# A change to a kernel

A Trainium2 kernel in Tile for eight cores. Each change is traced through the code before it is run; then its result is given, and at the end why.

## The inputs

From the reference program:

~~~python
D_MODEL = 1024
BATCH = 1
SEQ = 256
DEPTH = 2
DEC_BATCH = 1
DEC_SEQ = 512
PAST_LEN = 128
EPS = 1e-6
NEG_INF = -1e30
Q_BLOCK = 128
CONV_CH = 256
CONV_WIDTH = 31
SGU_CH = 256
SGU_GROUPS = 4
SGU_CHUNK = 128
MLA_HEADS = 4
MLA_Q_RANK = 256
MLA_KV_RANK = 128
MLA_NOPE = 64
MLA_ROPE = 32
MLA_V = 64
MLA_THETA = 10000.0
DIL_GROUPS = ((128, 1), (512, 4), (2048, 16))
N_DIL = 3
DIL_HEADS = 4
DIL_HEAD_DIM = 64
ROPE_THETA = 500000.0
ROPE_DIMS = DIL_HEAD_DIM // 4
N_BRANCH = 4
D_FF = 2816
FFN_CONV_WIDTH = 3
N_A = 2 * CONV_CH
N_B = 2 * SGU_CH
N_C = MLA_Q_RANK + MLA_KV_RANK + MLA_ROPE
N_D = 3 * N_DIL * DIL_HEADS * DIL_HEAD_DIM
N_G = N_BRANCH * D_MODEL
N_IN = N_A + N_B + N_C + N_D + N_G
IN_SPLITS = (N_A, N_A + N_B, N_A + N_B + N_C, N_A + N_B + N_C + N_D)
kernel_name = 'hybrid_gated_encoder'
~~~

The reference program's inputs, by name, type and shape, before any split over the cores:

~~~text
x_prompt: bfloat16 [1, 256, 1024]
x_sample: bfloat16 [1, 512, 1024]
attn_norm: bfloat16 [2, 1024]
w_in: bfloat16 [2, 1024, 7840]
conv_w: bfloat16 [2, 31, 256]
conv_b: bfloat16 [2, 256]
conv_ln_g: bfloat16 [2, 256]
conv_ln_b: bfloat16 [2, 256]
conv_w_o: bfloat16 [2, 256, 1024]
sgu_ln_g: bfloat16 [2, 256]
sgu_ln_b: bfloat16 [2, 256]
sgu_w_s: bfloat16 [2, 4, 128, 128]
sgu_b_s: bfloat16 [2, 4, 128]
sgu_w_o: bfloat16 [2, 256, 1024]
mla_g_cq: bfloat16 [2, 256]
mla_g_ckv: bfloat16 [2, 128]
mla_w_uq: bfloat16 [2, 256, 384]
mla_w_ukv: bfloat16 [2, 128, 512]
mla_g_qn: bfloat16 [2, 96]
mla_g_kn: bfloat16 [2, 96]
mla_w_o: bfloat16 [2, 256, 1024]
dil_g_qn: bfloat16 [2, 64]
dil_g_kn: bfloat16 [2, 64]
dil_w_o: bfloat16 [2, 256, 1024]
w_out: bfloat16 [2, 1024, 1024]
ffn_norm: bfloat16 [2, 1024]
ffn_w_up: bfloat16 [2, 1024, 5632]
ffn_conv_w: bfloat16 [2, 3, 5632]
ffn_conv_b: bfloat16 [2, 5632]
ffn_w_down: bfloat16 [2, 2816, 1024]
~~~

## The kernel

This version passes the check below. Parts that the changes do not touch are left out, as marked.

~~~python
import math
import numpy as np
from concourse import bass, mybir
F32 = mybir.dt.float32
F16 = mybir.dt.float16
BF = mybir.dt.bfloat16
AF = mybir.ActivationFunctionType
OP = mybir.AluOpType
AX = mybir.AxisListType.X
RG = [list(range(8))]
EPS = 1e-6
ALL = ("core_a", "core_b", "hbm")
DBG = False
def input_shard_spec():
    return {
        "x_prompt": (None, ALL, None),
        "x_sample": (None, ALL, None),
        "conv_w": (None, None, ALL),
        "conv_b": (None, ALL),
        "sgu_w_s": (None, ("core_a", "core_b"), None, None),
        "sgu_b_s": (None, ("core_a", "core_b"), None),
        "ffn_w_down": (None, ALL, None),
    }
def _tables():
    perm = np.zeros((96, 96), np.float32)
    for s in range(2):
# ... lines 27 to 33 left out
    c16[:96, 128:] = perm
    def rope(seq, dims, theta):
        inv = np.exp(np.float32(-math.log(theta)) * np.arange(0, dims, 2, dtype=np.float32) / np.float32(dims)).astype(np.float32)
        ang = (np.arange(seq, dtype=np.float32)[:, None] * inv[None, :]).astype(np.float32)
        return np.cos(ang).astype(np.float32), np.sin(ang).astype(np.float32)
# ... lines 39 to 45 left out
    mk = np.zeros((2, 128, 1792), np.float32)
# ... lines 47 to 66 left out
def kernel(tc, ins, outs):
    nc = tc.nc
    V, A, G, T = nc.vector, nc.scalar, nc.gpsimd, nc.tensor
# ... lines 70 to 75 left out
    def dbg(name, ap):
        if DBG:
            d = nc.dram_tensor("dbg_" + name, list(ap.shape), ap.dtype)
            nc.sync.dma_start(out=d[tuple(slice(None) for _ in ap.shape)], in_=ap)
    pp = tc.sbuf_pool(name="pp", bufs=1)
    ps = tc.psum_pool(name="ps", bufs=8)
    with pp as pp, ps as ps:
        def bank(p, shape, dt=F32):
            return ps.tile([p] + list(shape), dt, tag="bk", name="bk", bufs=6)
        def gbank(p, shape, dt=F32):
            return ps.tile([p] + list(shape), dt, tag="gk", name="gk", bufs=2)
        chain = []
        SYNC = mybir.DependencyInfo(mybir.DependencyClass.Sync, mybir.DependencyReason.DATA)
        NOSYNC = mybir.DependencyInfo(mybir.DependencyClass.NoSync, mybir.DependencyReason.DATA)
        def ins_of(i):
            return i.ins if hasattr(i, "ins") else i
        def order(i, prev):
            tc.add_manual_dep(ins_of(i), ins_of(prev).name, NOSYNC, reason="issue order")
        def wdma(out, in_, after=None):
            i = ins_of(nc.sync.dma_start(out=out, in_=in_))
            if len(chain) >= 3:
                tc.add_manual_dep(i, chain[-3], SYNC, reason="paced weight stream")
            if after is not None:
                tc.add_manual_dep(i, ins_of(after).name, SYNC, reason="weights follow the exchange")
            chain.append(i.name)
        def a2a(recv, send, stream, pat="R p S f -> S p R f", rep=False):
            with tc.collective(replica_groups=RG, shared_outs=[recv], sems=1, stream=stream) as cc:
                (sem,) = cc.sems
                kw = {"repeat" if rep else "rearrange": pat}
                inc = cc.remote_dma_broadcast_einops(recv, send, remote_sem=sem, **kw)
                cc.wait_inc(sem, inc, acquire=[recv])
        x = pp.tile([96, 1024], F32, name="x")
        xin = pp.tile([96, 1024], BF, name="xin")
        nc.sync.dma_start(out=xin[0:64, :], in_=ins["x_sample"][0, :, :])
        nc.sync.dma_start(out=xin[64:96, :], in_=ins["x_prompt"][0, :, :])
        c16 = pp.tile([128, 224], F16, name="c16")
        nc.scalar.dma_start(out=c16[:], in_=c16_d[:, :])
        vr = pp.tile([40, 128], BF, name="vr")
        o = 0
        for nm, w in (("attn_norm", 8), ("ffn_norm", 8), ("mla_g_cq", 2), ("mla_g_ckv", 1)):
            nc.scalar.dma_start(out=vr[o : o + 2 * w, :], in_=ins[nm][:, :].rearrange("l (r k) -> (l r) k", k=128))
            o += 2 * w
        BW = 1472
        brow = pp.tile([1, 2, BW], BF, name="brow", tag="wg", bufs=3)
        o = 0
        for nm, w in (("sgu_ln_g", 256), ("sgu_ln_b", 256), ("conv_ln_g", 256), ("conv_ln_b", 256),
                      ("mla_g_qn", 96), ("mla_g_kn", 96), ("dil_g_qn", 64), ("dil_g_kn", 64), ("sgu_b_s", 128)):
# ... lines 123 to 126 left out
        cv = pp.tile([32, 2, 32], BF, name="cv")
        nc.gpsimd.dma_start(out=cv[0:31, :, :], in_=ins["conv_w"][:, :, :].rearrange("l k c -> k l c"))
        nc.gpsimd.dma_start(out=cv[31:32, :, :], in_=ins["conv_b"][:, :].unsqueeze(0))
        wsr = pp.tile([128, 2, 128], BF, name="wsr", tag="wg", bufs=3)
        nc.gpsimd.dma_start(out=wsr[:], in_=ins["sgu_w_s"][:, 0, :, :].rearrange("l t s -> t l s"))
        id16, pm16 = c16[:, 0:128], c16[0:96, 128:224]
        c32 = pp.tile([128, 224], F32, name="c32")
# ... lines 134 to 136 left out
        idb = pp.tile([128, 128], BF, name="idb")
        V.tensor_copy(idb[:], id16)
        ones = pp.tile([1, 128], BF, name="ones")
        G.memset(ones[:], 1.0)
        mhalf = pp.tile([128, 8], F32, name="mhalf")
        G.memset(mhalf[:], -0.5)
        nb = pp.tile([32, 828], F16, name="nb")
        G.memset(nb[:], 0.0)
        vt = pp.tile([128, 40], F32, name="vt")
# ... lines 146 to 148 left out
        def small(l):
            d = {"g1": vt[:, 8 * l : 8 * l + 8], "g2": vt[:, 16 + 8 * l : 24 + 8 * l]}
            gc = pp.tile([128, 3], F32, name="gc%d" % l)
# ... lines 152 to 154 left out
            bc = pp.tile([96, 1024], BF, name="bc%d" % l)
            bcast = []
            for a in range(0, BW, 512):
# ... lines 158 to 164 left out
                else:
                    mg = pp.tile([96, 2, 96], F32, name="mg%d" % l)
                    A.mul(mg[:, 0, :], pb[0:96, 0:96], float(96 ** -0.5))
                    A.copy(mg[:, 1, :], pb[0:96, 96:192])
                    dg = pp.tile([96, 2, 64], F32, name="dg%d" % l)
                    A.mul(dg[:, 0, :], pb[0:96, 192:256], 0.125)
                    A.copy(dg[:, 1, :], pb[0:96, 256:320])
                    bs = pp.tile([32, 128], BF, name="bs%d" % l)
# ... lines 173 to 177 left out
            cw = pp.tile([128, 32], F32, name="cw%d" % l)
# ... lines 179 to 186 left out
            wT = pp.tile([96, 4, 128], BF, name="wT%d" % l)
# ... lines 188 to 195 left out
            fw = pp.tile([128, 6, 4], F32, name="fw%d" % l)
# ... lines 197 to 201 left out
        def diag(l):
            dgm = pp.tile([128, 31, 128], F16, name="dgm")
            G.tensor_tensor(dgm[:], id16.unsqueeze(1).to_broadcast([128, 31, 128]), sms[l]["cw"][:, 0:31].unsqueeze(2).to_broadcast([128, 31, 128]), OP.mult)
            return dgm
        def wview(ap):
            return ap.rearrange("(kt p) n -> p kt n", p=128)
        wi = ins["w_in"]
        def load_wc(l):
            wc = pp.tile([128, 8, 416], BF, name="wc")
            for k in range(2):
                wdma(wc[:, 4 * k : 4 * k + 4, :], wview(wi[l, 512 * k : 512 * k + 512, 1024:1440]))
            wq = pp.tile([128, 2, 384], BF, name="wq")
            wdma(wq[:], wview(ins["mla_w_uq"][l, :, :]))
            wkv = pp.tile([128, 512], BF, name="wkv")
            wdma(wkv[:], ins["mla_w_ukv"][l, :, :])
            return dict(wc=wc, wq=wq, wkv=wkv)
        def load_wd(l, after=None):
            wd = pp.tile([128, 8, 2304], BF, name="big", tag="big")
            for cb in range(5):
                c0, w = 512 * cb, 512 if cb < 4 else 256
                for k in range(2):
                    wdma(wd[:, 4 * k : 4 * k + 4, c0 : c0 + w], wview(wi[l, 512 * k : 512 * k + 512, 1440 + c0 : 1440 + c0 + w]), after)
            return wd
        def load_wab(l):
            wab = pp.tile([128, 8, 1024], BF, name="wab")
            for b in range(2):
                for k in range(2):
                    wdma(wab[:, 4 * k : 4 * k + 4, 512 * b : 512 * b + 512], wview(wi[l, 512 * k : 512 * k + 512, 512 * b : 512 * b + 512]))
            return wab
        def load_g(l, b, after=None):
            wg = pp.tile([128, 8, 512], BF, name="wg", tag="wg", bufs=3)
            for k in range(2):
                wdma(wg[:, 4 * k : 4 * k + 4, :], wview(wi[l, 512 * k : 512 * k + 512, 3744 + 512 * b : 4256 + 512 * b]), after)
            return wg
        def load_o(l):
            t = pp.tile([128, 2, 8, 1024], BF, name="big2", tag="big")
            wo, wout = t[:, 0], t[:, 1]
            wdma(wo[:, 0:2, :], wview(ins["conv_w_o"][l, :, :]))
            wdma(wo[:, 2:4, :], wview(ins["sgu_w_o"][l, :, :]))
            wdma(wo[0:64, 4:8, :], ins["mla_w_o"][l, :, :].rearrange("(h p) n -> p h n", p=64))
            wdma(wo[64:128, 4:8, :], ins["dil_w_o"][l, :, :].rearrange("(h p) n -> p h n", p=64))
            return wo, wout
        def load_out(l, wout):
            for k in range(4):
                wdma(wout[:, 2 * k : 2 * k + 2, :], wview(ins["w_out"][l, 256 * k : 256 * k + 256, :]))
        def load_f(l):
            up = pp.tile([128, 8, 2, 352], BF, name="up")
            for hh in range(2):
                wdma(up[:, :, hh, :], wview(ins["ffn_w_up"][l, :, bass.ds(pid * 352 + 2816 * hh, 352)]))
            dn = pp.tile([128, 3, 1024], BF, name="dn")
            wdma(dn[:, 0:2, :], wview(ins["ffn_w_down"][l, 0:256, :]))
            wdma(dn[0:96, 2, :], ins["ffn_w_down"][l, 256:352, :])
            return up, dn
        def rstd(pool, ms, n, p=96):
            t = pool.tile([128, 8], F32, name="rs_t")
            V.tensor_scalar(t[0:p, 0:n], ms, EPS, None, OP.add)
            r = pool.tile([128, 8], F32, name="rs_r")
            G.tensor_tensor(r[0:p, 0:n], t[0:p, 0:n], mhalf[0:p, 0:n], OP.pow)
            return r
        def newton(pool, ms, n, p=96):
            I32 = mybir.dt.int32
            xx = pool.tile([96, n], F32, name="nt_x")
            V.tensor_scalar(xx[:], ms, EPS, None, OP.add)
            y = pool.tile([96, n], F32, name="nt_y")
            V.tensor_scalar(y[:].bitcast(I32), xx[:].bitcast(I32), 1, -1, OP.logical_shift_right, OP.bitwise_xor)
            V.tensor_tensor(y[:].bitcast(I32), y[:].bitcast(I32), magic[:, 0:n], OP.add)
            a = pool.tile([96, n], F32, name="nt_a")
            for _ in range(3):
                V.tensor_tensor(a[:], y[:], y[:], OP.mult)
                V.scalar_tensor_tensor(a[:], a[:], -0.5, xx[:], OP.mult, OP.mult)
                V.scalar_tensor_tensor(y[:], a[:], 1.5, y[:], OP.add, OP.mult)
            return y
        magic = pp.tile([96, 32], mybir.dt.int32, name="magic")
        V.memset(magic[:], 0x5F3759DF + 1)
        rt = pp.tile([96, 96], F32, name="rt")
        nc.sync.dma_start(out=rt[:], in_=rt_d[bass.ds(pid, 1), :, :].rearrange("o p f -> (o p) f"))
        mk = pp.tile([128, 1792], BF, name="mk")
        w1 = load_wc(0)
        fr = pp.tile([4, 2, 2, 352], BF, name="fr", tag="wg", bufs=3)
        for hh in range(2):
# ... lines 282 to 288 left out
        for l in range(2):
# ... lines 290 to 292 left out
            with tc.sbuf_pool(name="pa%d" % l, bufs=1) as pa:
                X1r = pa.tile([96, 8, WX1], F16, name="X1r")
                X2r = pa.tile([128, 8, 384], F16, name="X2r")
                X3r = pa.tile([96, 8, 128], F16, name="X3r")
                X4r = pa.tile([64, 8, 96], F16, name="X4r")
                X5r = pa.tile([128, 8, 48], F16, name="X5r")
                gt = pa.tile([96, 4096], F16, name="gt")
                hT = pa.tile([128, 8, 96], F16, name="hT")
                u16 = pa.tile([96, 256], F16, name="u16")
                with tc.sbuf_pool(name="p1%d" % l, bufs=1) as p1:
                    X1s = p1.tile([96, 8, WX1], F16, name="X1s")
                    X2s = p1.tile([128, 8, 384], F16, name="X2s")
                    X3s = p1.tile([96, 8, 128], F16, name="X3s")
                    junk = p1.tile([96, 1024], BF, name="junk")
                    ms = p1.tile([96, 1], F32, name="ms")
                    A.activation(junk[:], x[:], AF.Square, scale=1.0 / 32.0, accum_out=ms[:])
                    r = newton(p1, ms[:], 1)
                    g1 = vt[:, 8 * l : 8 * l + 8]
                    if hp:
                        hTl = p1.tile([128, 8, 96], F16, name="hTl")
                        xn = p1.tile([96, 1024], F32, name="xn")
                        V.tensor_scalar(xn[:], x[:], r[0:96, 0:1], None, OP.mult)
                        for hh in range(2):
                            pt = bank(128, [4, 96])
# ... lines 317 to 319 left out
                            tmp = p1.tile([128, 4, 96], F32, name="tmp")
# ... lines 321 to 323 left out
                    else:
                        xn = p1.tile([96, 1024], F16, name="xn")
# ... lines 326 to 344 left out
                    if True:
                        if True:
                            ms2 = p1.tile([96, 2], F32, name="ms2")
                            A.activation(junk[:, 0:256], zc[:, 0:256], AF.Square, scale=1.0 / 16.0, accum_out=ms2[:, 0:1])
                            A.activation(junk[:, 256:384], zc[:, 256:384], AF.Square, scale=float(128 ** -0.5), accum_out=ms2[:, 1:2])
                            r2 = rstd(p1, ms2[:], 2)
                            cn = p1.tile([96, 384], F32, name="cn")
                            V.tensor_scalar(cn[:, 0:256], zc[:, 0:256], r2[0:96, 0:1], None, OP.mult)
                            V.tensor_scalar(cn[:, 256:384], zc[:, 256:384], r2[0:96, 1:2], None, OP.mult)
                            mskr = p1.tile([96, 1], F32, name="mskr")
                            A.activation(junk[:, 384:416], zc[:, 384:416], AF.Square, scale=float(96 ** -0.5), accum_out=mskr[:])
                            kr = p1.tile([96, 32], F32, name="kr")
                            V.tensor_tensor(kr[:], zc[:, 384:416], sm["mg"][:, 1, 64:96], OP.mult)
                            pt = bank(128, [3, 96])
                            for k in range(3):
                                T.transpose(pt[:, k, :], cn[:, 128 * k : 128 * k + 128], id32[0:96, 0:96])
                            chi = p1.tile([128, 3, 96], F16, name="chi")
                            gb = sm["gc"][:].unsqueeze(2).to_broadcast([128, 3, 96])
                            cl = []
                            if hp:
                                tmp = p1.tile([128, 3, 96], F32, name="tmp")
                                V.tensor_tensor(tmp[:], pt[:], gb, OP.mult)
                                A.copy(chi[:], tmp[:])
                                clo = p1.tile([128, 3, 96], F16, name="clo")
# ... lines 369 to 378 left out
                            for ci, c_ in enumerate(cl):
                                T.matmul(pkv[:], lhsT=c_[:, 2, :], rhs=w1["wkv"][:], start=ci == 0, stop=ci == len(cl) - 1)
                    pq4 = pq[:].rearrange("p (h d) -> p h d", h=4)
                    pkv4 = pkv[:].rearrange("p (h d) -> p h d", h=4)
                    sqm = p1.tile([96, 4, 160], F32, name="sqm")
                    A.activation(sqm[:, :, 0:96], pq4, AF.Square, scale=float(96 ** -0.5))
                    A.activation(sqm[:, :, 96:160], pkv4[:, :, 0:64], AF.Square, scale=float(96 ** -0.5))
                    qk = p1.tile([96, 8, 96], F32, name="qk")
                    V.tensor_tensor(qk[:, 0:4, :], pq4, sm["mg"][:, 0, :].unsqueeze(1).to_broadcast([96, 4, 96]), OP.mult)
                    V.tensor_tensor(qk[:, 4:8, 0:64], pkv4[:, :, 0:64], sm["mg"][:, 1, 0:64].unsqueeze(1).to_broadcast([96, 4, 64]), OP.mult)
                    msm = p1.tile([96, 8], F32, name="msm")
                    V.tensor_reduce(msm[:, 0:4], sqm[:, :, 0:96], AX, OP.add)
                    V.tensor_reduce(msm[:, 4:8], sqm[:, :, 96:160], AX, OP.add)
                    V.tensor_scalar(msm[:, 4:8], msm[:, 4:8], mskr[:], None, OP.add)
                    t1 = p1.tile([96, 5, 32], F32, name="t1")
                    t2 = p1.tile([96, 5, 32], F32, name="t2")
# ... lines 395 to 402 left out
                    qo = qk if hp else p1.tile([96, 8, 96], F16, name="qk16")
# ... lines 404 to 407 left out
                    if hp:
                        for e in range(2):
# ... lines 410 to 416 left out
                            else:
                                hi = X1s[:, :, 96:192].rearrange("p (h s) w -> p h s w", s=2)
                                lo = X1s[:, :, 192:288].rearrange("p (h s) w -> p h s w", s=2)
                                src = pt[:].unsqueeze(2).to_broadcast([96, 4, 2, 96])
                            A.copy(hi, src)
                            V.tensor_tensor(lo, src, hi, OP.subtract)
                    else:
                        pt = bank(96, [8, 96], F16)
                        for h in range(8):
                            T.transpose(pt[:, h, :], qo[:, h, :], pm16)
                        V.tensor_copy(X1s[:, :, 0:48], pt[:, 0:4, :].rearrange("p h (s w) -> p (h s) w", s=2))
                        A.copy(X1s[:, :, 48:144].rearrange("p (h s) w -> p h s w", s=2), pt[:, 4:8, :].unsqueeze(2).to_broadcast([96, 4, 2, 96]))
                    a2a(X1r[:], X1s[:], "s1")
                    dbg("X1r%d" % l, X1r[:])
                    wd = w1["wd"]
                    slot = [0, 1, 4, 5, 3, 2]
                    v16 = p1.tile([96, 4, 4, 64], F16, name="v16")
                    A.copy(v16[:, :, 1, :], pkv4[:, :, 64:128])
                    msd = p1.tile([96, 24], F32, name="msd")
                    qd = p1.tile([96, 4, 6, 64], F16, name="qd")
                    for cb in range(5):
                        w = 512 if cb < 4 else 256
                        z = bank(96, [512])
                        for kt in range(8):
                            zd_last = T.matmul(z[:, 0:w], lhsT=hT[:, kt, :], rhs=wd[:, kt, 512 * cb : 512 * cb + w], start=kt == 0, stop=kt == 7)
                        if cb < 3:
                            sqd = p1.tile([96, 8, 64], F32, name="sqd", bufs=2)
                            A.activation(sqd[:], z[:].rearrange("p (h d) -> p h d", h=8), AF.Square, scale=0.125)
                            for e in range(2):
                                t = 2 * cb + e
# ... lines 447 to 456 left out
                    d1 = p1.tile([96, 24, 16], F32, name="d1")
                    d2 = p1.tile([96, 24, 16], F32, name="d2")
# ... lines 459 to 466 left out
                    X2q = X2s[:].rearrange("p (h s) w -> p h s w", s=2)
                    def half(off, rows, src_fn, eng):
                        pt = bank(128, [4, 96], F16)
                        for h in range(4):
                            T.transpose(pt[0:rows, h, :], src_fn(h), pm16)
                        dst, src = X2s[0:rows, :, off : off + 48], pt[0:rows, :, :].rearrange("p h (s w) -> p (h s) w", s=2)
                        if eng is V:
                            V.tensor_copy(dst, src)
                        else:
                            A.copy(dst, src)
                    def full(off, rows, src_fn, eng):
                        pt = bank(128, [4, 96], F16)
                        for h in range(4):
                            T.transpose(pt[0:rows, h, :], src_fn(h), pm16)
                        dst, src = X2q[0:rows, :, :, off : off + 96], pt[0:rows, :, :].unsqueeze(2).to_broadcast([rows, 4, 2, 96])
                        if eng is V:
                            V.tensor_copy(dst, src)
                        else:
                            A.copy(dst, src)
# ... lines 486 to 491 left out
                    G.memset(X2s[64:128, :, 96:240], 0.0)
                    a2a(X2r[:], X2s[:], "s2")
                    dbg("X2r%d" % l, X2r[:])
                    za = gbank(96, [512])
                    zb = gbank(96, [512])
                    for z, o in ((za, 0), (zb, 512)):
                        for kt in range(8):
                            zb_last = T.matmul(z[:], lhsT=hT[:, kt, :], rhs=w1["wab"][:, kt, o : o + 512], start=kt == 0, stop=kt == 7)
                            if kt == 0:
                                order(zb_last, zd_last)
                    vg = p1.tile([96, 256], F32, name="vg")
                    A.activation(vg[:], zb[:, 256:512], AF.Gelu_apprx_tanh)
                    A.activation(u16[:], zb[:, 0:256], AF.Gelu_apprx_tanh)
                    th = p1.tile([96, 256], F32, name="th")
                    A.activation(th[:], za[:, 256:512], AF.Tanh, scale=0.5)
                    hc = p1.tile([96, 256], F16, name="hc")
                    V.scalar_tensor_tensor(hc[:], th[:], 1.0, za[:, 0:256], OP.add, OP.mult)
                    st = p1.tile([96, 6], F32, name="st")
                    V.bn_stats(st[:], vg[:])
                    mv = p1.tile([96, 2], F32, name="mv")
# ... lines 512 to 517 left out
                    for s in range(8):
                        T.transpose(pt[:, s, :], hc[:, 32 * s : 32 * s + 32], id16[0:96, 0:96])
                    A.copy(X3s[0:32, :, 0:96], pt[:])
                    G.memset(X3s[32:64, :, 0:96], 0.0)
                    G.memset(X3s[64:96, :, 0:96], 0.0)
                    a2a(X3r[:], X3s[:], "s3")
                    dbg("X3r%d" % l, X3r[:])
                def gate(b, prev):
                    z = gbank(96, [512])
                    for kt in range(8):
                        i = T.matmul(z[:], lhsT=hT[:, kt, :], rhs=wgs[b][:, kt, :], start=kt == 0, stop=kt == 7)
                        if kt == 0:
                            order(i, prev)
                    A.activation(gt[:, 512 * b : 512 * b + 512], z[:], AF.Tanh, scale=0.5)
                for b in range(3):
                    gate(b, zb_last)
                with tc.sbuf_pool(name="p2%d" % l, bufs=1) as p2:
                    X4s = p2.tile([64, 8, 96], F16, name="X4s")
                    X5s = p2.tile([128, 8, 48], F16, name="X5s")
                    V.tensor_copy(nb[:, 15:527].rearrange("p (r w) -> p r w", r=8), X3r[0:32, :, 0:64])
                    V.tensor_copy(nb[:, 557:813].rearrange("p (r w) -> p r w", r=8), X3r[0:32, :, 64:96])
                    cin = p2.tile([128, 3, 94], F16, name="cin")
# ... lines 540 to 566 left out
                    VF = p2.tile([128, 6, 128], F16, name="VF")
                    VH = p2.tile([128, 3, 128], F16, name="VH")
                    pvf = bank(128, [6, 128], F16)
                    cfull = X2r[:, :, 240:336].rearrange("p r (s w) -> p r s w", s=2)
                    vfc = p2.tile([128, 768], F16, name="vfc")
                    V.tensor_copy(vfc[:, 0:512].rearrange("p (r s w) -> p r s w", r=8, s=2), cfull[:, :, :, 0:32])
                    V.tensor_copy(vfc[:, 512:768].rearrange("p (r s w) -> p r s w", r=8, s=2), cfull[:, :, :, 32:48])
                    vhc = p2.tile([128, 3, 128], F16, name="vhc")
                    G.tensor_copy(vhc[:].rearrange("p t (r i) -> p t r i", r=8), X2r[:, :, 336:384].rearrange("p r (t i) -> p t r i", t=3))
                    qA = p2.tile([128, 3, 128], F16, name="qA")
                    got2 = V.tensor_copy(qA[:].rearrange("p t (r i) -> p t r i", r=8), X2r[:, :, 0:48].rearrange("p r (t i) -> p t r i", t=3))
                    qE = p2.tile([64, 3, 128], F16, name="qE")
                    G.tensor_copy(qE[:].rearrange("p t (r i) -> p t r i", r=8), X2r[0:64, :, 96:144].rearrange("p r (t i) -> p t r i", t=3))
                    nhl = 2 if hp else 1
                    qM = p2.tile([96, nhl, 3, 128], F16, name="qM")
                    for e in range(nhl):
# ... lines 583 to 592 left out
                    nm = p2.tile([128, 3, 4], F32, name="nm")
                    ls = p2.tile([128, 3, 4], F32, name="ls")
                    oraw = []
                    for t in range(3):
# ... lines 597 to 600 left out
                        ko = 96 if hp else 48
                        def keys(buf, rows, off):
                            return buf[rows, :, off : off + 96].rearrange("p r (s w) -> p r s w", s=2)[:, :, :, w0:w1_]
                        row96 = slice(0, 96)
                        if hp:
                            terms = [(0, 96), (1, 96), (0, 192)]
                        else:
                            terms = [(0, 48)]
                        for i, (qo, ko) in enumerate(terms):
                            T.matmul(sM[:, 0:nk], lhsT=qM[:, qo, t, :], rhs=keys(X1r, row96, ko), start=i == 0, stop=i == len(terms) - 1)
                        s0_ = bank(128, [512])
                        mo = [0, 512, 1024][t]
                        T.matmul(s0_[:, 0:nk], lhsT=idb[:], rhs=mk[:, mo : mo + nk], start=True, stop=False)
                        T.matmul(s0_[:, 0:nk], lhsT=qA[0:64, t, :], rhs=keys(X2r, slice(0, 64), 144), start=False, stop=True)
                        sG1 = bank(128, [128])
                        sG2 = bank(128, [128])
                        mo = 1280 if t < 2 else 1536
                        T.matmul(sG1[:], lhsT=idb[:], rhs=mk[:, mo : mo + 128], start=True, stop=False)
                        T.matmul(sG1[:], lhsT=qA[64:128, t, :], rhs=X2r[64:128, :, 48 + 16 * t : 64 + 16 * t], start=False, stop=True)
                        T.matmul(sG2[:], lhsT=idb[:], rhs=mk[:, mo + 128 : mo + 256], start=True, stop=False)
                        T.matmul(sG2[:], lhsT=qE[:, t, :], rhs=X2r[0:64, :, 48 + 16 * t : 64 + 16 * t], start=False, stop=True)
                        V.tensor_reduce(nm[:, t, 0:1], sM[:, 0:nk], AX, OP.max, negate=True)
                        V.tensor_reduce(nm[:, t, 1:2], s0_[:, 0:nk], AX, OP.max, negate=True)
                        V.tensor_reduce(nm[:, t, 2:3], sG1[:], AX, OP.max, negate=True)
                        V.tensor_reduce(nm[:, t, 3:4], sG2[:], AX, OP.max, negate=True)
                        P = p2.tile([128, 1280], F16, name="P", bufs=2)
                        A.activation(P[:, 0:nk], sM[:, 0:nk], AF.Exp, bias=nm[:, t, 0:1], accum_out=ls[:, t, 0:1])
                        A.activation(P[:, nk : 2 * nk], s0_[:, 0:nk], AF.Exp, bias=nm[:, t, 1:2], accum_out=ls[:, t, 1:2])
                        A.activation(P[:, 2 * nk : 2 * nk + 128], sG1[:], AF.Exp, bias=nm[:, t, 2:3], accum_out=ls[:, t, 2:3])
                        A.activation(P[:, 2 * nk + 128 : 2 * nk + 256], sG2[:], AF.Exp, bias=nm[:, t, 3:4], accum_out=ls[:, t, 3:4])
                        nch = nk // 128
                        tot = 2 * nch + 2
                        PT = p2.tile([128, 10, 128], F16, name="PT", bufs=2)
                        for c0 in range(0, tot, 5):
                            c1 = min(tot, c0 + 5)
                            pp_ = bank(128, [5, 128], F16)
                            for c in range(c0, c1):
                                T.transpose(pp_[:, c - c0, :], P[:, 128 * c : 128 * c + 128], id16)
                            V.tensor_copy(PT[:, c0:c1, :], pp_[:, 0 : c1 - c0, :])
                        po = bank(128, [4, 64])
                        vc0 = 0 if t < 2 else 4
                        for c in range(nch):
                            T.matmul(po[:, 0, :], lhsT=PT[:, c, :], rhs=VF[:, vc0 + c, 64:128], start=c == 0, stop=c == nch - 1)
                        for c in range(nch):
                            T.matmul(po[:, 1, :], lhsT=PT[:, nch + c, :], rhs=VF[:, vc0 + c, 0:64], start=c == 0, stop=c == nch - 1)
                        T.matmul(po[:, 2, :], lhsT=PT[:, 2 * nch, :], rhs=VH[:, t, 0:64], start=True, stop=True)
                        av = T.matmul(po[:, 3, :], lhsT=PT[:, 2 * nch + 1, :], rhs=VH[:, t, 64:128], start=True, stop=True)
                        oraw.append(po)
                        for b in ((3, 4), (5,), (6, 7))[t]:
                            gate(b, av)
                    mn = p2.tile([128, 3], F32, name="mn")
                    V.tensor_reduce(mn[:], nm[:, :, 1:4], AX, OP.min)
                    wt = p2.tile([128, 3, 4], F32, name="wt")
                    V.tensor_tensor(wt[:, :, 1:4], nm[:, :, 1:4], mn[:].unsqueeze(2).to_broadcast([128, 3, 3]), OP.subtract)
                    A.activation(wt[:, :, 1:4], wt[:, :, 1:4], AF.Exp, scale=-1.0)
                    V.memset(wt[:, :, 0:1], 1.0)
                    tmpw = p2.tile([128, 3, 4], F32, name="tmpw")
                    V.tensor_tensor(tmpw[:], wt[:], ls[:], OP.mult)
                    den = p2.tile([128, 2, 3], F32, name="den")
# ... lines 660 to 663 left out
                    o16 = p2.tile([128, 3, 128], F16, name="o16")
                    for t in range(3):
                        po = oraw[t]
                        V.tensor_scalar(o16[:, t, 0:64], po[:, 0, :], den[:, 0, t : t + 1], None, OP.mult)
                        acc = p2.tile([128, 64], F32, name="acc", bufs=2)
                        V.tensor_scalar(acc[:], po[:, 1, :], wt[:, t, 1:2], None, OP.mult)
                        V.scalar_tensor_tensor(acc[:], po[:, 2, :], wt[:, t, 2:3], acc[:], OP.mult, OP.add)
                        V.scalar_tensor_tensor(o16[:, t, 64:128], po[:, 3, :], wt[:, t, 3:4], acc[:], OP.mult, OP.add)
                    pt = bank(128, [3, 128], F16)
                    for t in range(3):
# ... lines 674 to 677 left out
                    load_out(l, wout)
# ... lines 679 to 687 left out
                    xc = p2.tile([96, 8, 32], F32, name="xc")
                    A.copy(xc[:], pa4[:, :, 0:32])
                    xcf = xc[:].rearrange("p s c -> p (s c)")
                    st = p2.tile([96, 6], F32, name="st")
                    V.bn_stats(st[:], xcf)
                    mv = p2.tile([96, 2], F32, name="mv")
# ... lines 694 to 698 left out
                    th = p2.tile([96, 256], F32, name="th")
                    A.activation(th[:], xcf, AF.Tanh)
                    hab = p2.tile([96, 512], F16, name="hab")
# ... lines 702 to 706 left out
                    habT = p2.tile([128, 4, 96], F16, name="habT")
                    A.copy(habT[:], pt[:])
                    oT = p2.tile([128, 4, 96], F16, name="oT")
# ... lines 710 to 717 left out
                    tb = p2.tile([96, 4, 1024], F16, name="tb")
# ... lines 719 to 730 left out
                    mT = p2.tile([128, 8, 96], F16, name="mT")
# ... lines 732 to 745 left out
            with tc.sbuf_pool(name="pf%d" % l, bufs=1) as pf:
                h2s = pf.tile([128, 8, 96], F16, name="h2s")
                hf = pf.tile([128, 2, 8, 4, 96], F16, name="hf")
                rss = pf.tile([128, 2, 8, 4, 96], F16, name="rss")
                rsr = pf.tile([128, 2, 8, 4, 96], F16, name="rsr")
                junk = pf.tile([96, 1024], BF, name="junk")
                ms = pf.tile([96, 1], F32, name="ms")
                A.activation(junk[:], x[:], AF.Square, scale=1.0 / 32.0, accum_out=ms[:])
                r = rstd(pf, ms[:], 1)
                xn = pf.tile([96, 1024], F16, name="xn")
                V.tensor_scalar(xn[:], x[:], r[0:96, 0:1], None, OP.mult)
                for hh in range(2):
                    pt = bank(128, [4, 96], F16)
# ... lines 759 to 764 left out
                h3 = pf.tile([128, 3, 770], F16, name="h3")
                for m in range(3):
                    w = 128 if m < 2 else 96
                    us = []
                    if m == 1 and l == 0:
                        w1["wd"] = load_wd(1, first)
                    for hh in range(2):
                        z1 = bank(128, [512])
                        z0 = bank(128, [256])
                        for kt in range(8):
                            lw = up[:, kt, hh, 128 * m : 128 * m + w]
                            mm = T.matmul(z1[0:w, :], lhsT=lw, rhs=hf[:, kt // 4, :, kt % 4, 0:64], start=kt == 0, stop=kt == 7)
                            T.matmul(z0[0:w, :], lhsT=lw, rhs=hf[:, kt // 4, :, kt % 4, 64:96], start=kt == 0, stop=kt == 7)
                        if m == 0 and hh == 0:
                            first = mm
                        zz = pf.tile([128, 772], F16, name="zz", bufs=2)
# ... lines 781 to 786 left out
                        t = pf.tile([128, 770], F16, name="tt", bufs=2)
                        V.tensor_scalar(t[0:w, 0:769], zz[0:w, 1:770], f[:, 1:2], f[:, 3:4], OP.mult, OP.add)
                        t2 = pf.tile([128, 770], F16, name="tt2", bufs=2)
                        V.scalar_tensor_tensor(t2[0:w, 0:769], zz[0:w, 0:769], f[:, 0:1], t[0:w, 0:769], OP.mult, OP.add)
                        uu = pf.tile([128, 770], F16, name="uu", bufs=3)
                        V.scalar_tensor_tensor(uu[0:w, 0:769], zz[0:w, 2:771], f[:, 2:3], t2[0:w, 0:769], OP.mult, OP.add)
                        us.append(uu)
                    sa = pf.tile([128, 770], F16, name="sa", bufs=2)
# ... lines 795 to 797 left out
                for n in range(8):
                    z1 = bank(128, [512])
                    z0 = bank(128, [256])
                    for m in range(3):
                        w = 128 if m < 2 else 96
                        lw = dn[0:w, m, 128 * n : 128 * n + 128]
                        T.matmul(z1[:], lhsT=lw, rhs=h3[0:w, m, 0:512], start=m == 0, stop=m == 2)
                        T.matmul(z0[:], lhsT=lw, rhs=h3[0:w, m, 513:769], start=m == 0, stop=m == 2)
                    A.copy(rss[:, n // 4, :, n % 4, 0:64], z1[:].rearrange("p (r w) -> p r w", r=8))
                    V.tensor_copy(rss[:, n // 4, :, n % 4, 64:96], z0[:].rearrange("p (r w) -> p r w", r=8))
                    if n % 4 == 3:
# ... lines 809 to 817 left out
        with tc.sbuf_pool(name="pz", bufs=1) as pz:
            xo = pz.tile([96, 2, 512], BF, name="xo")
            ev = pz.tile([96, 2, 8, 512], BF, name="ev")
# ... lines 821 to 827 left out
~~~

## The check

Each version is built for the chip and then run in the instruction-level simulator with its race detector on. The run must end, and the outputs must be finite and agree with the reference within bounds. A version can fail by a data race, a semaphore race, a deadlock, NaN or inf, wrong values, a read of memory that it has not written, or a refusal by the build. The simulator fills memory that was never written with NaN and refuses most reads of bytes that still belong to an earlier tile. Tile gives a tile its slot at its first write; tiles of one tag take their slots in the order in which the code first writes them, while other ready work may be reordered; a deadlock over slots is found when the kernel is built.

## Change 1, to the kernel above

~~~diff
--- before.py
+++ after.py
@@ -81,9 +81,11 @@
     ps = tc.psum_pool(name="ps", bufs=8)
     with pp as pp, ps as ps:
         def bank(p, shape, dt=F32):
-            return ps.tile([p] + list(shape), dt, tag="bk", name="bk", bufs=6)
+            return ps.tile([p] + list(shape), dt, tag="bk", name="bk", bufs=5)
+        def zbank(p, shape, dt=F32):
+            return ps.tile([p] + list(shape), dt, tag="zk", name="zk", bufs=2)
         def gbank(p, shape, dt=F32):
-            return ps.tile([p] + list(shape), dt, tag="gk", name="gk", bufs=2)
+            return ps.tile([p] + list(shape), dt, tag="gk", name="gk", bufs=1)
         chain = []
         SYNC = mybir.DependencyInfo(mybir.DependencyClass.Sync, mybir.DependencyReason.DATA)
         NOSYNC = mybir.DependencyInfo(mybir.DependencyClass.NoSync, mybir.DependencyReason.DATA)
@@ -258,17 +260,24 @@
             r = pool.tile([128, 8], F32, name="rs_r")
             G.tensor_tensor(r[0:p, 0:n], t[0:p, 0:n], mhalf[0:p, 0:n], OP.pow)
             return r
-        def newton(pool, ms, n, p=96):
+        def newton(pool, ms, n, extra=None):
             I32 = mybir.dt.int32
             xx = pool.tile([96, n], F32, name="nt_x")
-            V.tensor_scalar(xx[:], ms, EPS, None, OP.add)
+            if extra is None:
+                V.tensor_scalar(xx[:], ms, EPS, None, OP.add)
+            else:
+                V.tensor_scalar(xx[:], ms, EPS, extra, OP.add, OP.add)
             y = pool.tile([96, n], F32, name="nt_y")
             V.tensor_scalar(y[:].bitcast(I32), xx[:].bitcast(I32), 1, -1, OP.logical_shift_right, OP.bitwise_xor)
             V.tensor_tensor(y[:].bitcast(I32), y[:].bitcast(I32), magic[:, 0:n], OP.add)
+            V.tensor_scalar(xx[:], xx[:], -0.5, None, OP.mult)
             a = pool.tile([96, n], F32, name="nt_a")
             for _ in range(3):
-                V.tensor_tensor(a[:], y[:], y[:], OP.mult)
-                V.scalar_tensor_tensor(a[:], a[:], -0.5, xx[:], OP.mult, OP.mult)
+                if n == 1:
+                    V.tensor_scalar(a[:], y[:], y[:], xx[:], OP.mult, OP.mult)
+                else:
+                    V.tensor_tensor(a[:], y[:], y[:], OP.mult)
+                    V.tensor_tensor(a[:], a[:], xx[:], OP.mult)
                 V.scalar_tensor_tensor(y[:], a[:], 1.5, y[:], OP.add, OP.mult)
             return y
         magic = pp.tile([96, 32], mybir.dt.int32, name="magic")
@@ -304,9 +313,10 @@
                     X2s = p1.tile([128, 8, 384], F16, name="X2s")
                     X3s = p1.tile([96, 8, 128], F16, name="X3s")
                     junk = p1.tile([96, 1024], BF, name="junk")
-                    ms = p1.tile([96, 1], F32, name="ms")
-                    A.activation(junk[:], x[:], AF.Square, scale=1.0 / 32.0, accum_out=ms[:])
-                    r = newton(p1, ms[:], 1)
+                    ms = p1.tile([96, 2], F32, name="ms")
+                    for hh in range(2):
+                        A.activation(junk[:, 512 * hh : 512 * hh + 512], x[:, 512 * hh : 512 * hh + 512], AF.Square, scale=1.0 / 32.0, accum_out=ms[:, hh : hh + 1])
+                    r = newton(p1, ms[:, 0:1], 1, ms[:, 1:2])
                     g1 = vt[:, 8 * l : 8 * l + 8]
                     if hp:
                         hTl = p1.tile([128, 8, 96], F16, name="hTl")
@@ -349,8 +359,9 @@
                             A.activation(junk[:, 256:384], zc[:, 256:384], AF.Square, scale=float(128 ** -0.5), accum_out=ms2[:, 1:2])
                             r2 = rstd(p1, ms2[:], 2)
                             cn = p1.tile([96, 384], F32, name="cn")
-                            V.tensor_scalar(cn[:, 0:256], zc[:, 0:256], r2[0:96, 0:1], None, OP.mult)
-                            V.tensor_scalar(cn[:, 256:384], zc[:, 256:384], r2[0:96, 1:2], None, OP.mult)
+                            V.tensor_copy(cn[:], zc[:, 0:384])
+                            rr = p1.tile([96, 2], F32, name="rr")
+                            V.tensor_scalar(rr[:], r2[0:96, 0:2], float(96 ** -0.5), None, OP.mult)
                             mskr = p1.tile([96, 1], F32, name="mskr")
                             A.activation(junk[:, 384:416], zc[:, 384:416], AF.Square, scale=float(96 ** -0.5), accum_out=mskr[:])
                             kr = p1.tile([96, 32], F32, name="kr")
@@ -381,11 +392,11 @@
                     pq4 = pq[:].rearrange("p (h d) -> p h d", h=4)
                     pkv4 = pkv[:].rearrange("p (h d) -> p h d", h=4)
                     sqm = p1.tile([96, 4, 160], F32, name="sqm")
-                    A.activation(sqm[:, :, 0:96], pq4, AF.Square, scale=float(96 ** -0.5))
-                    A.activation(sqm[:, :, 96:160], pkv4[:, :, 0:64], AF.Square, scale=float(96 ** -0.5))
+                    A.activation(sqm[:, :, 0:96], pq4, AF.Square, scale=rr[:, 0:1])
+                    A.activation(sqm[:, :, 96:160], pkv4[:, :, 0:64], AF.Square, scale=rr[:, 1:2])
                     qk = p1.tile([96, 8, 96], F32, name="qk")
-                    V.tensor_tensor(qk[:, 0:4, :], pq4, sm["mg"][:, 0, :].unsqueeze(1).to_broadcast([96, 4, 96]), OP.mult)
-                    V.tensor_tensor(qk[:, 4:8, 0:64], pkv4[:, :, 0:64], sm["mg"][:, 1, 0:64].unsqueeze(1).to_broadcast([96, 4, 64]), OP.mult)
+                    V.scalar_tensor_tensor(qk[:, 0:4, :], pq4, r2[0:96, 0:1], sm["mg"][:, 0, :].unsqueeze(1).to_broadcast([96, 4, 96]), OP.mult, OP.mult)
+                    V.scalar_tensor_tensor(qk[:, 4:8, 0:64], pkv4[:, :, 0:64], r2[0:96, 1:2], sm["mg"][:, 1, 0:64].unsqueeze(1).to_broadcast([96, 4, 64]), OP.mult, OP.mult)
                     msm = p1.tile([96, 8], F32, name="msm")
                     V.tensor_reduce(msm[:, 0:4], sqm[:, :, 0:96], AX, OP.add)
                     V.tensor_reduce(msm[:, 4:8], sqm[:, :, 96:160], AX, OP.add)
@@ -425,18 +436,19 @@
                         for h in range(8):
                             T.transpose(pt[:, h, :], qo[:, h, :], pm16)
                         V.tensor_copy(X1s[:, :, 0:48], pt[:, 0:4, :].rearrange("p h (s w) -> p (h s) w", s=2))
-                        A.copy(X1s[:, :, 48:144].rearrange("p (h s) w -> p h s w", s=2), pt[:, 4:8, :].unsqueeze(2).to_broadcast([96, 4, 2, 96]))
+                        A.copy(X1s[:, 0:4, 48:144].rearrange("p (h s) w -> p h s w", s=2), pt[:, 4:6, :].unsqueeze(2).to_broadcast([96, 2, 2, 96]))
+                        V.tensor_copy(X1s[:, 4:8, 48:144].rearrange("p (h s) w -> p h s w", s=2), pt[:, 6:8, :].unsqueeze(2).to_broadcast([96, 2, 2, 96]))
                     a2a(X1r[:], X1s[:], "s1")
                     dbg("X1r%d" % l, X1r[:])
                     wd = w1["wd"]
                     slot = [0, 1, 4, 5, 3, 2]
                     v16 = p1.tile([96, 4, 4, 64], F16, name="v16")
-                    A.copy(v16[:, :, 1, :], pkv4[:, :, 64:128])
+                    A.mul(v16[:, :, 1, :], pkv4[:, :, 64:128], r2[0:96, 1:2])
                     msd = p1.tile([96, 24], F32, name="msd")
                     qd = p1.tile([96, 4, 6, 64], F16, name="qd")
                     for cb in range(5):
                         w = 512 if cb < 4 else 256
-                        z = bank(96, [512])
+                        z = zbank(96, [512])
                         for kt in range(8):
                             zd_last = T.matmul(z[:, 0:w], lhsT=hT[:, kt, :], rhs=wd[:, kt, 512 * cb : 512 * cb + w], start=kt == 0, stop=kt == 7)
                         if cb < 3:
@@ -492,8 +504,8 @@
                     G.memset(X2s[64:128, :, 96:240], 0.0)
                     a2a(X2r[:], X2s[:], "s2")
                     dbg("X2r%d" % l, X2r[:])
-                    za = gbank(96, [512])
-                    zb = gbank(96, [512])
+                    za = zbank(96, [512])
+                    zb = zbank(96, [512])
                     for z, o in ((za, 0), (zb, 512)):
                         for kt in range(8):
                             zb_last = T.matmul(z[:], lhsT=hT[:, kt, :], rhs=w1["wab"][:, kt, o : o + 512], start=kt == 0, stop=kt == 7)
@@ -523,7 +535,7 @@
                     a2a(X3r[:], X3s[:], "s3")
                     dbg("X3r%d" % l, X3r[:])
                 def gate(b, prev):
-                    z = gbank(96, [512])
+                    z = (gbank, zbank)[b == 1](96, [512])
                     for kt in range(8):
                         i = T.matmul(z[:], lhsT=hT[:, kt, :], rhs=wgs[b][:, kt, :], start=kt == 0, stop=kt == 7)
                         if kt == 0:
@@ -612,32 +624,33 @@
                         mo = [0, 512, 1024][t]
                         T.matmul(s0_[:, 0:nk], lhsT=idb[:], rhs=mk[:, mo : mo + nk], start=True, stop=False)
                         T.matmul(s0_[:, 0:nk], lhsT=qA[0:64, t, :], rhs=keys(X2r, slice(0, 64), 144), start=False, stop=True)
-                        sG1 = bank(128, [128])
-                        sG2 = bank(128, [128])
+                        sG = bank(128, [2, 128])
+                        sG1, sG2 = sG[:, 0, :], sG[:, 1, :]
                         mo = 1280 if t < 2 else 1536
-                        T.matmul(sG1[:], lhsT=idb[:], rhs=mk[:, mo : mo + 128], start=True, stop=False)
-                        T.matmul(sG1[:], lhsT=qA[64:128, t, :], rhs=X2r[64:128, :, 48 + 16 * t : 64 + 16 * t], start=False, stop=True)
-                        T.matmul(sG2[:], lhsT=idb[:], rhs=mk[:, mo + 128 : mo + 256], start=True, stop=False)
-                        T.matmul(sG2[:], lhsT=qE[:, t, :], rhs=X2r[0:64, :, 48 + 16 * t : 64 + 16 * t], start=False, stop=True)
+                        T.matmul(sG1, lhsT=idb[:], rhs=mk[:, mo : mo + 128], start=True, stop=False)
+                        T.matmul(sG1, lhsT=qA[64:128, t, :], rhs=X2r[64:128, :, 48 + 16 * t : 64 + 16 * t], start=False, stop=True)
+                        T.matmul(sG2, lhsT=idb[:], rhs=mk[:, mo + 128 : mo + 256], start=True, stop=False)
+                        T.matmul(sG2, lhsT=qE[:, t, :], rhs=X2r[0:64, :, 48 + 16 * t : 64 + 16 * t], start=False, stop=True)
                         V.tensor_reduce(nm[:, t, 0:1], sM[:, 0:nk], AX, OP.max, negate=True)
                         V.tensor_reduce(nm[:, t, 1:2], s0_[:, 0:nk], AX, OP.max, negate=True)
-                        V.tensor_reduce(nm[:, t, 2:3], sG1[:], AX, OP.max, negate=True)
-                        V.tensor_reduce(nm[:, t, 3:4], sG2[:], AX, OP.max, negate=True)
+                        V.tensor_reduce(nm[:, t, 2:4], sG[:], AX, OP.max, negate=True)
                         P = p2.tile([128, 1280], F16, name="P", bufs=2)
                         A.activation(P[:, 0:nk], sM[:, 0:nk], AF.Exp, bias=nm[:, t, 0:1], accum_out=ls[:, t, 0:1])
                         A.activation(P[:, nk : 2 * nk], s0_[:, 0:nk], AF.Exp, bias=nm[:, t, 1:2], accum_out=ls[:, t, 1:2])
-                        A.activation(P[:, 2 * nk : 2 * nk + 128], sG1[:], AF.Exp, bias=nm[:, t, 2:3], accum_out=ls[:, t, 2:3])
-                        A.activation(P[:, 2 * nk + 128 : 2 * nk + 256], sG2[:], AF.Exp, bias=nm[:, t, 3:4], accum_out=ls[:, t, 3:4])
+                        A.activation(P[:, 2 * nk : 2 * nk + 128], sG1, AF.Exp, bias=nm[:, t, 2:3], accum_out=ls[:, t, 2:3])
+                        A.activation(P[:, 2 * nk + 128 : 2 * nk + 256], sG2, AF.Exp, bias=nm[:, t, 3:4], accum_out=ls[:, t, 3:4])
                         nch = nk // 128
                         tot = 2 * nch + 2
                         PT = p2.tile([128, 10, 128], F16, name="PT", bufs=2)
                         for c0 in range(0, tot, 5):
                             c1 = min(tot, c0 + 5)
-                            pp_ = bank(128, [5, 128], F16)
+                            pp_ = zbank(128, [5, 128], F16)
                             for c in range(c0, c1):
                                 T.transpose(pp_[:, c - c0, :], P[:, 128 * c : 128 * c + 128], id16)
                             V.tensor_copy(PT[:, c0:c1, :], pp_[:, 0 : c1 - c0, :])
-                        po = bank(128, [4, 64])
+                        if t != 1:
+                            pob = bank(128, [2 if t == 0 else 1, 4, 64])
+                        po = pob[:, t % 2]
                         vc0 = 0 if t < 2 else 4
                         for c in range(nch):
                             T.matmul(po[:, 0, :], lhsT=PT[:, c, :], rhs=VF[:, vc0 + c, 64:128], start=c == 0, stop=c == nch - 1)
@@ -646,7 +659,7 @@
                         T.matmul(po[:, 2, :], lhsT=PT[:, 2 * nch, :], rhs=VH[:, t, 0:64], start=True, stop=True)
                         av = T.matmul(po[:, 3, :], lhsT=PT[:, 2 * nch + 1, :], rhs=VH[:, t, 64:128], start=True, stop=True)
                         oraw.append(po)
-                        for b in ((3, 4), (5,), (6, 7))[t]:
+                        for b in ((), (3,), (4, 5))[t]:
                             gate(b, av)
                     mn = p2.tile([128, 3], F32, name="mn")
                     V.tensor_reduce(mn[:], nm[:, :, 1:4], AX, OP.min)
@@ -675,6 +688,8 @@
                     V.tensor_copy(X5s[:].rearrange("p r (t i) -> p t r i", t=3), pt[:].rearrange("p t (r i) -> p t r i", r=8))
                     a2a(X5r[:], X5s[:], "s5")
                     dbg("X5r%d" % l, X5r[:])
+                    gate(6, av)
+                    gate(7, av)
                     load_out(l, wout)
                     up, dn = load_f(l)
                     if l == 0:
@@ -749,9 +764,10 @@
                 rss = pf.tile([128, 2, 8, 4, 96], F16, name="rss")
                 rsr = pf.tile([128, 2, 8, 4, 96], F16, name="rsr")
                 junk = pf.tile([96, 1024], BF, name="junk")
-                ms = pf.tile([96, 1], F32, name="ms")
-                A.activation(junk[:], x[:], AF.Square, scale=1.0 / 32.0, accum_out=ms[:])
-                r = rstd(pf, ms[:], 1)
+                ms = pf.tile([96, 2], F32, name="ms")
+                for hh in range(2):
+                    A.activation(junk[:, 512 * hh : 512 * hh + 512], x[:, 512 * hh : 512 * hh + 512], AF.Square, scale=1.0 / 32.0, accum_out=ms[:, hh : hh + 1])
+                r = newton(pf, ms[:, 0:1], 1, ms[:, 1:2])
                 xn = pf.tile([96, 1024], F16, name="xn")
                 V.tensor_scalar(xn[:], x[:], r[0:96, 0:1], None, OP.mult)
                 for hh in range(2):
@@ -770,7 +786,7 @@
                         w1["wd"] = load_wd(1, first)
                     for hh in range(2):
                         z1 = bank(128, [512])
-                        z0 = bank(128, [256])
+                        z0 = (zbank, zbank, gbank)[(2 * m + hh) % 3](128, [256])
                         for kt in range(8):
                             lw = up[:, kt, hh, 128 * m : 128 * m + w]
                             mm = T.matmul(z1[0:w, :], lhsT=lw, rhs=hf[:, kt // 4, :, kt % 4, 0:64], start=kt == 0, stop=kt == 7)
@@ -797,7 +813,7 @@
                 dbg("h3%d" % l, h3[:, 0:2, 0:768])
                 for n in range(8):
                     z1 = bank(128, [512])
-                    z0 = bank(128, [256])
+                    z0 = (zbank, zbank, gbank)[n % 3](128, [256])
                     for m in range(3):
                         w = 128 if m < 2 else 96
                         lw = dn[0:w, m, 128 * n : 128 * n + 128]
~~~

### Trace

1. The hunks in order.
 - PSUM tags: `bk` goes 6→5, `zk` is new with 2, `gk` goes 2→1.
 - `newton`: argument `p` becomes `extra`, xx is pre-scaled by -0.5, and n==1 uses two pointer scalars.
 - Phase 1: `ms` becomes [96,2], filled by two half-row Squares.
 - MLA: `cn` is a plain copy, `rr` is new, and `r2` is applied after the up-projections (sqm, qk, v16).
 - The X1s copy is split between two engines.
 - z, za, zb and gate 1 move to `zk`.
 - `sG` merges sG1 and sG2 in one bank; `pp_` moves to `zk`; `pob` holds t=0 and t=1 together.
 - Gates are redistributed, with 6 and 7 after the s5 exchange.
 - FFN: ms halves and newton in `pf`; z0 rotates over `zk`, `zk`, `gk`.

2. PSUM space. 5+2+1 = 8 tiles of one bank each, which is all eight banks. `pob` [2,4,64] fp32 is 2048 B, exactly one bank. `sG` is 1024 B, and `pp_` [5,128] F16 is 1280 B. Nothing crosses a bank.

3. newton arithmetic. xx = ms0 + EPS + ms1, and y is seeded from xx's bits before `V.tensor_scalar(xx[:], xx[:], -0.5, None, OP.mult)`. Then a = y·y·(-0.5x) and y = (a+1.5)·y, the same iteration as before. The scalars `y[:]` and `xx[:]` are both F32 [96,1], so they share a dtype as the Trainium skill's Vector pages require. In `pf`, `magic[:, 0:1]` was written long before, and `r[0:96, 0:1]` fits [96,1]. Any hidden caller that passes a fourth argument cannot be seen; the tiles were already fixed at 96 rows, so one has little reason to exist.

4. Do the two halves cover the whole row? hh=0 covers 0:512 and hh=1 covers 512:1024. Each has scale 1/32 squared and writes its own `ms` column. Both columns are read, so the sum equals the old mean.

5. Delayed normalisation. The token is the output partition of pq and pkv, because `lhsT=c_[:, 2, :]` has tokens as columns; r2 therefore factors out per partition. sqm squares pq·r2·96^-0.5, the old value. qk multiplies by r2 column 0 for q and column 1 for k, and v16 by column 1. kr and mskr read zc itself and stay as they were. The gain `gb` acts on channels and commutes with r2. chi now holds unnormalised F16 values, projections of a normalised row, so the relative rounding is unchanged unless the range is extreme.

6. `r2` lives in `rs_r`, one slot in p1, and is now read as late as the v16 `A.mul`. Can a later `rstd(p1, ...)` in the left-out lines block on it for ever? The later tile would wait for r2's readers: rr, qk and v16. v16 needs only pkv and r2, both made earlier, plus a fresh tile. None of these readers needs the later rstd, so ready work can run ahead and no cycle forms. `rr` is written by V before sqm reads it.

7. The X1s split. Heads 0:2 times s=2 give destinations 0..3 from pt[4:6]; destinations 4..7 come from pt[6:8]. Together these are all eight, before `a2a(X1r[:], X1s[:], "s1")`. ACT and DVE reading one bank at once would collide, but same-bank accesses of two engines within a tile are serialised by the framework.

8. `zk` in phase 1. z for cb=0..4, then za, zb and gate 1, take its two slots in that order. Each z's printed readers are evacuations. za is released after th and hc, zb after vg and u16, and none waits for gate 1. Gate 0 and gate 2 share the only `gk` slot; gate 2 waits for gate 0's Tanh, which needs only gate 0's matmuls. `pp_` follows in `zk` and is drained by V each time.

9. `bk` in attention. t=0: sM, s0_, sG, pob = 4. t=1: sM, s0_, sG beside pob, and the fifth slot and released ones serve. t=2: sM, s0_, sG, pob and the new pob = 5 at most. sM and s0_ are released by the max and Exp, which need nothing from the new pob. The `pt` that follows can reuse a score slot. Phase 1 now puts z elsewhere, which lowers `bk` pressure while pq and pkv are held.

10. `pob` indexing: `pob[:, t % 2]` gives 0, 1, 0, and t=2 has its own tile with one row. Starting t=1's groups clears written bits over the bank, including t=0's, but t=0's four groups are finished and the data stays. Within one t each group ends before the next begins. The reads in o16 come after t=1's writes in code and are ordered on the bank.

11. `sG` written bits. Order: start on sG1, accumulate sG1, start on sG2, accumulate sG2. Might the ready mask matmul of sG2 jump ahead of sG1's accumulation, clear its bit and lose the mask? Two TensorE writes to the same bank within one tile keep queue order, so the clear arrives after sG1 is complete. The reduce `nm[:, t, 2:4]` gives two columns from [128,2,128], matching sG1 and sG2.

12. Row tiles in `sG`. sG1's accumulation uses `qA[64:128, t, :]`, rows 64..127; sG2's uses `qE[:, t, :]`, rows 0..63. The Trainium skill on PSUM says different row tiles may not write one bank × quadrant at the same time, and queue order alone does not prevent that. Are they adjacent? No: the idb matmul onto sG2 spans all 128 rows and lies between them. It conflicts with row groups 64..127 before it and 0..63 after it, and the TensorE page has matmuls start and complete in program order. A direct overlap of the half tiles is thus kept apart by the full-array matmul. A half-to-full pair in one bank is new, and a stricter detector could object; this is the residual doubt.

13. Gates. The lists (), (3,), (4,5), then 6 and 7, cover 3..7 once each. The `wg` slots of gates 6 and 7 follow the release of gates 3 and 4, which need `hT`, their weights, av and the one `gk` slot. Where wgs is filled is left out. gt columns 3072:4096 are written before the tb stage. `load_out` follows in the code, and no printed gate 3..5 needs it.

14. FFN z0. Indices 0..5 give z,z,g,z,z,g; n=0..7 gives z,z,g,z,z,g,z,z. Each is paired with a `bk` z1 and drained per trip, so no slot waits on a later one.

15. Weighing. No printed line gives a certain fault. The riskiest new access is the shared `sG` bank with two row tiles; the full-row `T.matmul(sG2, lhsT=idb[:], ...)` between them closes it. Second is the longer life of r2 in one slot, closed by its readers' independence. The forecast is a pass.

Verdict before the run: it passes the check (chance of passing: 72 in 100).

### Result

The version failed with a data race.

~~~text
concourse.bass_interp.WorkerRaceCondition: Worker process crashed during simulation: 1 (exit code 1), 2 (exit code 1), 3 (exit code 1), 4 (exit code 1), 5 (exit code 1), 6 (exit code 1), 7 (exit code 1), 8 (exit code 1)
Worker 1 raised bass_rust.PsumBankConflict: PSUM bank conflict (core 0): PE WRITE(bk_815) and the earlier PE WRITE(bk_815) both use PSUM bank 4, partitions 0-31, and nothing orders them: the earlier instruction is PE instruction #491 and engine PE is only synchronized with PE instructions through #459. PSUM collision: two Tensor Engine matmuls from different row tiles (stationary operands at SBUF partitions 64 and 0, tiling mode 64x128) write the same PSUM bank quadrant (partitions 0-127 and 0-127) without ordering. The PE array runs different row tiles of one tiling mode concurrently; on trn2 [cut]
Prior Instruction I-817 :  PE Matmult out=[dt.float32@bk_815_set:[[256, 128], [1, 128]]] in=[dt.float16@X2r_183_set+196656:[[3072, 64], [384, 8], [1, 16]], dt.float16@qA_772_set+24576:[[384, 64], [1, 128]]] start_tensor_calc=False stop_tensor_calc=True tile_size=(64, 128) tile_position=(64, 0) ldweights=False  layer=timed_kernel
Current Instruction I-819 :  PE Matmult out=[dt.float32@bk_815_set+128:[[256, 128], [1, 128]]] in=[dt.float16@X2r_183_set+48:[[3072, 64], [384, 8], [1, 16]], dt.float16@qE_774_set:[[384, 64], [1, 128]]] start_tensor_calc=False stop_tensor_calc=True tile_size=(64, 128) tile_position=(0, 0) ldweights=False  update:S[PE_88]+=4 layer=timed_kernel
Prior Instruction Traceback:
File "kernel.py", line 631, in kernel
T.matmul(sG1, lhsT=qA[64:128, t, :], rhs=X2r[64:128, :, 48 + 16 * t : 64 + 16 * t], start=False, stop=True)
~~~

## Trying a fix

The message sets I-819, the `qE[:, t, :]` matmul from partition 0, against the earlier I-817 (PE #491), the `qA[64:128, t, :]` matmul from partition 64. Both write bk_815 in bank 4; PE is synchronized only through #459. The text is cut after "on trn2". X2r offset 196656 = 64·3072 + 48 makes this t=0. The line `sG = bank(128, [2, 128])` set it off: disjoint columns still share bank and quadrants. Step 12 names the pair, but for the check the `idb` matmul between them supplies only queue order, which is insufficient across row tiles. A repair must supply separate banks or a completion wait; separate `bk` tiles restore the arrangement that passed. The combined max must then split. The printed `pob` matmuls all contract over 128 rows, so they need no change.

~~~diff
--- before.py
+++ after.py
@@ -625,6 +625,5 @@
                         T.matmul(s0_[:, 0:nk], lhsT=idb[:], rhs=mk[:, mo : mo + nk], start=True, stop=False)
                         T.matmul(s0_[:, 0:nk], lhsT=qA[0:64, t, :], rhs=keys(X2r, slice(0, 64), 144), start=False, stop=True)
-                        sG = bank(128, [2, 128])
-                        sG1, sG2 = sG[:, 0, :], sG[:, 1, :]
+                        sG1, sG2 = bank(128, [128])[:], bank(128, [128])[:]
                         mo = 1280 if t < 2 else 1536
                         T.matmul(sG1, lhsT=idb[:], rhs=mk[:, mo : mo + 128], start=True, stop=False)
@@ -634,5 +633,6 @@
                         V.tensor_reduce(nm[:, t, 0:1], sM[:, 0:nk], AX, OP.max, negate=True)
                         V.tensor_reduce(nm[:, t, 1:2], s0_[:, 0:nk], AX, OP.max, negate=True)
-                        V.tensor_reduce(nm[:, t, 2:4], sG[:], AX, OP.max, negate=True)
+                        V.tensor_reduce(nm[:, t, 2:3], sG1, AX, OP.max, negate=True)
+                        V.tensor_reduce(nm[:, t, 3:4], sG2, AX, OP.max, negate=True)
                         P = p2.tile([128, 1280], F16, name="P", bufs=2)
                         A.activation(P[:, 0:nk], sM[:, 0:nk], AF.Exp, bias=nm[:, t, 0:1], accum_out=ls[:, t, 0:1])
~~~

The two half-array writers no longer share a live bank, and reuse waits for the readers. The new risk is `bk` pressure: four scores plus `pob` fill its five slots at t=0 and t=1. At t=2 the new `pob` makes six, so it waits for a score tile whose max and Exp do not need it; no cycle follows. A fault hidden behind this early stop, such as in rounding or the left-out consumers, remains possible. Chance of passing: 83 in 100.

The patched version passed the check.

The run confirms that separate banks cure the reported race and that five `bk` slots build without deadlock; it was not run on a chip. It gives up the shared score bank and combined max, keeping the other hunks, none proven alone. The slot count guessed that `sM`, allocated in left-out lines, uses `bk`. "A repair must supply separate banks or a completion wait" is too narrow: placing both matmuls in one row tile would also do.

## Why change 1 failed

Two matmuls from different row tiles may not write one bank × quadrant at the same time, even at disjoint columns. The Trainium skill's PSUM page leaves that ordering to software, and two TensorE instructions in one tile get queue order only. Before the change `sG1` and `sG2` were separate live tiles, which never share a bank.

The PSUM page measured error 1004 for overlapping row tiles at four or more columns. Whether the intervening full-array matmul would keep these two apart on a chip was not run.

The trace in hindsight. Step 12 found the exact pair and closed it wrongly: "A direct overlap of the half tiles is thus kept apart by the full-array matmul." It took program order of start and completion as an order between row tiles. The TensorE page also says that matmuls in different row groups run concurrently, so that order does not rule out an overlap. The printed slices `qA[64:128, t, :]` and `qE[:, t, :]`, with one `sG`, were enough to reject the change. The patched version puts their outputs in separate banks again.

Step 11 used queue order for a full-array `idb` matmul after a half-array one, a pair that the message does not report; it does not reach the two row tiles. Step 15 then said that the `idb` matmul "closes it", although step 12 had left a doubt that a stricter detector could object. Its statement that "No printed line gives a certain fault" was false as well.

To carry over. When a change merges PSUM tiles into one bank, list the start partition and row count of the operands of every matmul that writes it; matmuls of one tiling mode from different row tiles that write the same quadrant of it need a wait or an explicit drain between them, or separate banks, unless they are recast to use one row tile, and the check does not accept an intervening full-array matmul in the queue as that order.
